# A change to a kernel

A Trainium2 kernel in Tile. Each change is traced through the code before it is run; then its result is given, and at the end why.

## The inputs

From the reference program:

~~~python
D_MODEL = 1024
BATCH = 1
SEQ = 1024
DEPTH = 1
BRANCH_WIDTH = D_MODEL
N_BRANCHES = 3
CHUNK = 128
GMLP_GROUPS = 8
GMLP_GROUP_DIM = BRANCH_WIDTH // GMLP_GROUPS
CONV_WIDTH = 31
XATTN_HEADS = 4
XATTN_HEAD_DIM = BRANCH_WIDTH // XATTN_HEADS
MEM_LEN = 256
OFF_A_U = 0
OFF_A_V = OFF_A_U + BRANCH_WIDTH
OFF_A_G = OFF_A_V + BRANCH_WIDTH
OFF_B_A = OFF_A_G + BRANCH_WIDTH
OFF_B_B = OFF_B_A + BRANCH_WIDTH
OFF_B_G = OFF_B_B + BRANCH_WIDTH
OFF_C_Q = OFF_B_G + BRANCH_WIDTH
OFF_C_G = OFF_C_Q + BRANCH_WIDTH
OFF_MERGE = OFF_C_G + BRANCH_WIDTH
N_IN = OFF_MERGE + N_BRANCHES * D_MODEL
RMS_EPS = 1e-6
LN_EPS = 1e-5
kernel_name = "hybrid_gmlp_conformer_xattn_gated_merge"
_first_inputs = setup_inputs
_narrow_inputs = setup_inputs
~~~

The reference program's inputs, by name, type and shape:

~~~text
x: float32 [1, 1024, 1024]
mem: float32 [1, 256, 1024]
norm_g: float32 [1, 1024]
mem_norm_g: float32 [1, 1024]
w_in: float32 [1, 1024, 11264]
gmlp_ln_g: float32 [1, 1024]
gmlp_ln_b: float32 [1, 1024]
w_s: float32 [1, 8, 128, 128]
b_s: float32 [1, 8, 128]
conv_w: float32 [1, 31, 1024]
conv_b: float32 [1, 1024]
conv_ln_g: float32 [1, 1024]
conv_ln_b: float32 [1, 1024]
w_kv: float32 [1, 1024, 2048]
w_branch: float32 [1, 3, 1024, 1024]
w_out: float32 [1, 1024, 1024]
final_norm_g: float32 [1024]
~~~

## The kernel

This version passes the check below. Parts that the changes do not touch are left out, as marked.

~~~python
from contextlib import ExitStack
import concourse.bass as bass
import concourse.tile as tile
from concourse import mybir
from concourse.masks import make_identity
from concourse._compat import with_exitstack
F32 = mybir.dt.float32
F32R = mybir.dt.float32r
AF = mybir.ActivationFunctionType
ALU = mybir.AluOpType
AX = mybir.AxisListType
PSUM = bass.MemoryType.PSUM
DRAM = bass.MemoryType.DRAM
P = 128
D = 1024
S = 1024
KT = D // P
TT = S // P
H = 512
M = 256
MT = M // P
HEADS = 4
HD = 256
TAPS = 31
PAD = TAPS - 1
RMS_EPS = 1e-6
LN_EPS = 1e-5
BLK_U, BLK_V, BLK_GA, BLK_BA, BLK_BB, BLK_GB, BLK_Q, BLK_GC, BLK_M0 = range(9)
(COL_NORM, COL_MEMN, COL_CLG, COL_CLB, COL_CB, COL_LNG, COL_LNB) = range(0, 56, 8)
# ... lines 30 to 36 stand in the diff
    wpool = ctx.enter_context(tc.tile_pool(name="wpool", bufs=2))
    slots = ctx.enter_context(tc.tile_pool(name="slots", bufs=NSLOT))
    small = ctx.enter_context(tc.tile_pool(name="small", bufs=2))
    dram = ctx.enter_context(tc.tile_pool(name="dram", bufs=1, space=DRAM))
    ps1 = ExitStack()
    bank1 = ps1.enter_context(tc.tile_pool(name="bank1", bufs=8, space=PSUM))
    uid = [0]
    def nm(s):
        uid[0] += 1
        return f"{s}_{uid[0]}"
    def slot(dt=F32, shape=(P, 1024), s="s"):
        return slots.tile(list(shape), dt, tag="slot", name=nm(s))
    def op(shape=(P, 2, H), s="op"):
        return wpool.tile(list(shape), F32R, tag="op", name=nm(s), bufs=NOP)
    def half(s="u"):
        return wpool.tile([P, H], F32, tag="half", name=nm(s), bufs=NHALF)
    def bank(s="b"):
        return bank1.tile([P, H], F32, tag="b", name=nm(s))
    def f(ap):
        return ap.bitcast(F32)
    def split(src, hi, lo):
        A.copy(hi, src)
        V.tensor_tensor(lo, src, f(hi), ALU.subtract)
    def keep(ins):
        tc.keep_in_program_order(ins)
    def raw_load(src, pin=False):
        raw = wpool.tile([P, 1024], F32, tag="raw", name=nm("raw"), bufs=NRAW)
        ins = nc.sync.dma_start(out=raw, in_=src)
        if pin:
            keep(ins)
        return raw
    def wchunk(src, raw=None):
        hi, lo = op((P, 1024), "whi"), op((P, 1024), "wlo")
        split(raw_load(src) if raw is None else raw, hi, lo)
        return hi, lo
    def flat(ps):
        return ps.rearrange("p a b -> p (a b)")
    def rsqrt(a, w):
        s = small.tile([P, w], F32, tag=f"rs_s{w}", name=nm("rs_s"))
        y = small.tile([P, w], F32, tag=f"rs_y{w}", name=nm("rs_y"))
        t = small.tile([P, w], F32, tag=f"rs_t{w}", name=nm("rs_t"))
        A.activation(out=s, in_=a, func=AF.Sqrt)
        V.reciprocal(out=y, in_=s)
        V.tensor_tensor(t, y, y, ALU.mult)
        V.tensor_tensor(t, t, a, ALU.mult)
# ... lines 82 to 102 stand in the diff
        else:
            sq = slot(shape=(P, w), s="sq")
            A.activation(out=sq, in_=src, func=AF.Square)
            V.tensor_tensor(acc_tile, acc_tile, sq, ALU.add)
    def store(dst, src):
        G.dma_start(out=dst, in_=src)
    def load(src, dt=F32, shape=(P, 1024), s="ld", eng=None):
        t = slot(dt, shape, s)
        (eng or (nc.sync if dt == F32 else G)).dma_start(out=t, in_=src)
        return t
    def spill(s, dt=F32, shape=(P, S)):
# ... lines 114 to 159 stand in the diff
    def k_out(e, ps):
        hd, e2 = divmod(e, 2)
        if e2 == 0:
            kks[hd] = slot(F32R, (P, 2, 2, M), "k")
        kk = kks[hd]
        tmp = half("kt")
        V.tensor_tensor(tmp[:, :M], ps[:, :M], mrb, ALU.mult)
        split(tmp[:, :M], kk[:, 0, e2, :], kk[:, 1, e2, :])
        if e2 == 1:
            store(kdram[hd], f(kks.pop(hd)))
    late = []
    xg = [None] * KT
    def x_gain(k):
        v = xr[k][:, :H]
        xg[k] = slot(F32R, (P, 2, H), "xg")
# ... lines 175 to 208 stand in the diff
        V.scalar_tensor_tensor(out=v, in0=v, scalar=c1(COL_NORM, k), in1=rb[:, c * H:(c + 1) * H],
                               op0=ALU.mult, op1=ALU.mult)
# ... lines 211 to 230 stand in the diff
                    k = 2 * c + kk2
                    ws = slice(kk2 * H, (kk2 + 1) * H)
# ... lines 233 to 239 stand in the diff
            tmp = half("vt")
            A.activation(out=tmp, in_=pst[m], func=AF.Copy, scale=mr[:, m:m + 1])
            for hh in range(2):
                hs = slice(hh * HD, (hh + 1) * HD)
                split(tmp[:, hs], vv[hh][:, 0, m, :], vv[hh][:, 1, m, :])
        for hh in range(2):
            store(vdram[hf * 2 + hh], f(vv[hh]))
    T1, T2, T3, T4 = [], [], [], []
    def combine(k):
        b11, b12 = xr[k][:, :H], xr[k][:, H:]
        b21, b22 = xr[k + 4][:, :H], xr[k + 4][:, H:]
        t1, t2 = half("t1"), half("t2")
        for lst, o, x0, x1 in ((T1, t1, b12, b11), (T2, t2, b22, t1), (T3, b12, b22, b12), (T4, b21, b21, t2)):
            V.tensor_tensor(o, x0, x1, ALU.subtract)
            q = slot(F32R, (P, 2, H), "T")
            split(o, q[:, 0, :], q[:, 1, :])
            lst.append(q)
    nx = 0
    vadram = spill("vad", shape=(TT, P, D))
    for th in range(2):
        va = [slot(s="va") for _ in range(4)]
        for ch in range(2):
            pst = [bank() for _ in range(4)]
            for c in range(4):
                hi, lo = wchunk(None, raw_load(wv[ch * 4 + c], True))
                for t in range(4):
                    ts_ = slice(t * P, (t + 1) * P)
                    for kk2 in range(2):
                        k = 2 * c + kk2
                        q = B[k // 4][1][k % 4] if th else xg[k]
                        ws = slice(kk2 * H, (kk2 + 1) * H)
                        for j, (a, w) in enumerate(((0, hi), (1, hi), (0, lo))):
                            T.matmul(pst[t], q[:, a, ts_], w[:, ws], start=(k == 0 and j == 0),
                                     stop=(k == KT - 1 and j == 2))
# ... lines 274 to 284 stand in the diff
                elif i % 2 == 0:
                    x_norm(i // 2, 0)
                    x_norm(i // 2 + 4, 0)
                else:
                    combine(i // 2)
            for t in range(4):
                A.activation(out=va[t][:, ch * H:(ch + 1) * H], in_=pst[t], func=AF.Gelu_apprx_tanh,
                             scale=1.0 if th else xrs[:, t:t + 1])
        mv = small.tile([P, 4, 2], F32, tag="mv", name=nm("mv"))
        for t in range(4):
            st = small.tile([P, 2, 6], F32, tag="st", name=nm("st"))
            for hf in range(2):
                V.bn_stats(out=st[:, hf, :], in_=va[t][:, hf * H:(hf + 1) * H])
            V.bn_aggr(out=mv[:, t, :], in_=st)
        va_a = small.tile([P, 4], F32, tag="vaa", name=nm("va_a"))
        V.tensor_scalar(va_a, mv[:, :, 1], LN_EPS, None, ALU.add)
        vr = rsqrt(va_a, 4)
        vm = small.tile([P, 4], F32, tag="vam", name=nm("va_m"))
        V.scalar_tensor_tensor(out=vm, in0=mv[:, :, 0], scalar=-1.0, in1=vr, op0=ALU.mult, op1=ALU.mult)
        for t in range(4):
            A.activation(out=va[t], in_=va[t], func=AF.Identity, scale=vr[:, t:t + 1], bias=vm[:, t:t + 1])
            store(vadram[th * 4 + t], va[t])
    pend = []
    def prod(ps, w, m, start, stop):
        for k in range(4):
            ks = slice(k * P, (k + 1) * P)
            for j, (a, b) in enumerate(((0, 0), (0, 1), (1, 0))):
                T.matmul(ps, w[:, a, ks], m[k][:, b, :], start=(start and k == 0 and j == 0),
                         stop=(stop and k == 3 and j == 2), skip_group_check=not start)
    def operand(src):
# ... lines 315 to 321 stand in the diff
        V.tensor_tensor(s1, a21, a22, ALU.add)
        V.tensor_tensor(s2, s1, a11, ALU.subtract)
        o11 = operand(a11)
        x, z = bank("x"), bank("z")
        prod(x, o11, B[0][0], True, True)
        p1 = half("p1")
# ... lines 328 to 339 stand in the diff
        prod(x, os2, T2, False, True)
        u2 = half("u2")
        A.copy(u2, x)
        os1 = operand(s1)
        y = bank("y")
        prod(y, os1, T1, True, True)
        os3 = operand(s3)
# ... lines 347 to 352 stand in the diff
        def fin1():
            prod(x, o22, T4, False, True)
        def fin2():
            prod(y, os4, B[1][1], False, True)
            V.tensor_tensor(ca[:, H:], y, u2, ALU.add)
            consume(ca, cb, x)
        pend.extend((fin1, fin2))
    def apply(func):
        def go(ca, cb, x):
            A.activation(out=ca, in_=ca, func=func)
            A.activation(out=cb[:, :H], in_=x, func=func)
            A.activation(out=cb[:, H:], in_=cb[:, H:], func=func)
        return go
    def finish(ca, cb, x):
        A.copy(cb[:, :H], x)
    def kept(fn, then):
        def go(ca, cb, x):
            fn(ca, cb, x)
            then(ca, cb)
        return go
    todo = []
    def pump(n):
        while n and todo:
            try:
                next(todo[0])
                n -= 1
            except StopIteration:
                todo.pop(0)
    cdram = [spill("cd") for _ in range(KT)]
    csum = slot(s="csum")
    def conv(e, g):
        cw = COL_CW + e * TAPS
        a = slot(s="conv") if e else csum
        V.tensor_scalar(a, g, col[:, cw + PAD:cw + PAD + 1], c1(COL_CB, e), ALU.mult, ALU.add)
        yield
        for j in range(PAD):
            n = S - PAD + j
            V.scalar_tensor_tensor(out=a[:, PAD - j:], in0=g[:, :n], scalar=col[:, cw + j:cw + j + 1],
                                   in1=a[:, PAD - j:], op0=ALU.mult, op1=ALU.add)
            yield
        store(cdram[e], a)
        if e:
            V.tensor_tensor(csum, csum, a, ALU.add)
            yield
    def to_dram(dst):
        def go(p):
            def then(ca, cb):
# ... lines 400 to 407 left out
    held = {}
    def hold(key):
        def then(ca, cb):
            held[key] = (ca, cb)
        return then
    def glu(p):
        def then(ca, cb):
# ... lines 415 to 422 left out
        keep(nc.sync.dma_start(out=ws, in_=wst[:, 2 * p:2 * p + 2, :]))
        keep(nc.sync.dma_start(out=bsb.rearrange("p g t -> p (g t)"),
                               in_=bs[:, 2 * p * P:(2 * p + 2) * P].broadcast_to([P, 2 * P])))
        G.affine_select(out=ws, in_=ws, pattern=[[0, 2], [1, P]], compare_op=ALU.is_ge, fill=0.0, base=0,
                        channel_multiplier=-1)
# ... lines 428 to 430 left out
        ps = bank("ws")[:, :2 * P]
# ... lines 432 to 435 left out
    def hold_u(p):
        def then(ca, cb):
# ... lines 438 to 445 left out
    def ugate(p):
        def then(ca, cb):
            ws, bsb = gate.pop(p)
            for i, (c, u) in enumerate(zip((ca, cb), held.pop("u"))):
                V.tensor_tensor(c, c, u, ALU.mult)
                g = 2 * p + i
                va = vas.pop(g, None) or va_load(g)
                for hf in range(2):
                    ps = bank("sp")
                    for t in range(4):
                        T.matmul(ps[:, t * P:(t + 1) * P], va[:, 4 * hf + t, :], ws[:, i, :], start=True, stop=True)
                    ps4 = ps.rearrange("p (a b) -> p a b", b=P)
                    V.scalar_tensor_tensor(out=ps4, in0=ps4, scalar=c1(COL_LNG, g),
                                           in1=bsb[:, i:i + 1, :].broadcast_to([P, 4, P]),
                                           op0=ALU.mult, op1=ALU.add)
                    hs = slice(hf * H, (hf + 1) * H)
                    V.tensor_tensor(c[:, hs], c[:, hs], ps, ALU.mult)
            to_dram(udram)(p)(ca, cb)
        return then
    SUMB = {"1": (0,), "2": (2,), "6": (0, 4, 6), "5": (4, 6), "7": (0, 4), "4": (6,), "3": (0, 2, 4, 6)}
    SUMO = {"1": (0,), "2": (2,), "6": (0, 4, 6), "5": (0, 4), "7": (4, 6), "4": (0, 2, 4, 6), "3": (6,)}
    sdram = {(w, i, j): [dram.tile([P, 2 * H], F32, name=nm("sw")) for _ in range(2)]
             for w in range(2) for i in SUMB for j in range(2)}
    unstored = []
    def flush():
        while unstored:
            store(*unstored.pop(0))
    def wsum(w, i, j):
        t = slot(F32R, s="ws")
        for n, b in enumerate((SUMB, SUMO)[w][i]):
            src = (wb1, wo)[w][b + j]
            if n:
                G.dma_start(out=f(t), in_=src, accum_op=ALU.add)
            else:
                nc.sync.dma_start(out=f(t), in_=src)
                flush()
            yield
        hi = slot(F32R, s="wsh")
        split(f(t), hi, t)
        unstored.extend(((sdram[w, i, j][0], f(hi)), (sdram[w, i, j][1], f(t))))
        yield
    sums = [wsum(w, i, j) for w in range(2) for i in SUMB for j in range(2)]
    def spump(n):
        while n and sums:
            try:
                next(sums[0])
                n -= 1
            except StopIteration:
# ... lines 494 to 499 stand in the diff
        for i, (blk, fn, then) in enumerate((
            (BLK_BB, sig, hold("b")),
            (BLK_BA, finish, glu(p)),
            (BLK_U, gelu, hold_u(p)),
            (BLK_GA, silu, ugate(p)),
            (BLK_GC, silu, to_dram(sgcdram)(p)),
            (BLK_GB, silu, to_dram(sgbdram)(p)),
            (BLK_Q, finish, to_dram(qdram)(p)),
            (BLK_M0, sig, to_dram(gdram[0])(p)),
# ... lines 509 to 525 stand in the diff
    order = [(n, d) for n in (0, 2) for d in range(KT)]
    raws = []
    def fetch(upto):
        for i in range(len(raws), min(upto, len(order))):
            raws.append(raw_load(wbr[order[i][0] // 2, order[i][1]], True))
    def weights(n, d):
# ... lines 532 to 550 stand in the diff
    psum = ctx.enter_context(tc.tile_pool(name="psum", bufs=4, space=PSUM))
    def acc(shape=(P, 2, H)):
        return psum.tile(list(shape), F32, tag="acc", name=nm("acc"))
    def misc():
        return acc()[:, 0, :]
    def proj(n, d, xhi, xlo, between=None):
        hi, lo = ready.pop((n, d), None) or weights(n, d)
        fetch(order.index((n, d)) + 1 + NFETCH)
        ps = acc()
        for k in range(KT):
            if k == 4 and between:
                between()
            ks = slice(k * P, (k + 1) * P)
            for j, (w, m) in enumerate(((hi, xhi), (hi, xlo), (lo, xhi))):
                for hf in range(2):
                    T.matmul(ps[:, hf, :], w[:, ks], m[k][:, hf * H:(hf + 1) * H],
                             start=(k == 0 and j == 0), stop=(k == KT - 1 and j == 2))
        return flat(ps)
    def merge(n, d, between=None):
        g = load(gdram[n][d], s="gate")
        ps = proj(n, d, bhi, blo, between)
        V.tensor_tensor(g, ps, g, ALU.mult)
# ... lines 573 to 575 left out
    def tokens(src, hd, tb, s):
        t = slot(shape=(P, 2, H), s=s)
        for d in range(2):
            nc.sync.dma_start(out=t[:, d, :], in_=src[2 * hd + d][:, tb * H:(tb + 1) * H])
        return t
    def att_q(n):
# ... lines 582 to 585 left out
        for d in range(2):
            qf = wpool.tile([P, H], F32, tag="sum", name=nm("qf"), bufs=NSUM)
            nc.sync.dma_start(out=qf, in_=qdram[2 * hd + d][:, tb * H:(tb + 1) * H])
            split(qf, qh[:, d, :], ql[:, d, :])
        unit[n] = (qh, ql)
    def att_softmax(n):
        q = unit.pop(n)
        kk = kv[n // 2][0]
        ps = acc((P, 4, M))
        for i in range(4):
            for d in range(2):
                for j, (a, b) in enumerate(((0, 0), (1, 0), (0, 1))):
# ... lines 598 to 600 left out
        V.tensor_reduce(out=nmx, in_=ps, axis=AX.X, op=ALU.max)
# ... lines 602 to 604 left out
        for i in range(4):
            A.activation(out=ex[:, i, :], in_=ps[:, i, :], func=AF.Exp, bias=nmx[:, i:i + 1], scale=1.0 / 16.0,
                         accum_out=sm[:, i:i + 1])
        rc = small.tile([P, 4], F32, tag="rc", name=nm("rc"))
        V.reciprocal(out=rc, in_=sm)
# ... lines 610 to 612 left out
    def att_probs(n):
        ex = unit.pop(n)
        ps = acc((P, MT, H))
        for m in range(MT):
            for i in range(4):
                T.transpose(ps[:, m, i * P:(i + 1) * P], ex[:, i, m * P:(m + 1) * P], ident)
        hi = slot(F32R, (P, MT, H), "phi")
        lo = slot(F32R, (P, MT, H), "plo")
        split(ps, hi, lo)
        unit[n] = (hi, lo)
    def att_out(n):
        hd, tb = divmod(n, 2)
        p2 = unit.pop(n)
        vv = kv[hd][1]
        sg = tokens(sgcdram, hd, tb, "sgc")
        ps = acc()
        for d in range(2):
            for m in range(MT):
                for j, (a, b) in enumerate(((0, 0), (0, 1), (1, 0))):
                    T.matmul(ps[:, d, :], vv[:, a, m, d * P:(d + 1) * P], p2[b][:, m, :],
                             start=(m == 0 and j == 0), stop=(m == MT - 1 and j == 2))
        V.tensor_tensor(sg, ps, sg, ALU.mult)
# ... lines 635 to 640 left out
    def events(i):
        for n, at in enumerate(ATT):
# ... lines 643 to 646 left out
        for n, at in enumerate(ATT):
# ... lines 648 to 651 left out
    for e in range(NPRE, KT):
        branch_tile(e, load(udram[e], s="bra"))
        if e == EQ:
            att_q(0)
    merged = [None] * KT
    for d in range(KT):
        merged[d] = merge(0, d, lambda: events(2 * d))
# ... lines 659 to 664 stand in the diff
        if 2 * (e // 2) < NSPILL:
            branch_tile(e, load(brcdram[e], s="brc"))
        else:
            bhi[e] = slot(F32R, s="bhi")
            blo[e] = slot(F32R, s="blo")
            for tb in range(2):
                hs = slice(tb * H, (tb + 1) * H)
                split(unit[2 * (e // 2) + tb][:, e % 2, :], bhi[e][:, hs], blo[e][:, hs])
    cm = []
# ... lines 674 to 680 stand in the diff
    def normed(e):
        V.scalar_tensor_tensor(out=cm[e], in0=cm[e], scalar=c1(COL_CLG, e), in1=crb, op0=ALU.mult, op1=ALU.mult)
        A.activation(out=cm[e], in_=cm[e], func=AF.Silu, bias=c1(COL_CLB, e))
        sg = load(sgbdram[e], s="sgb", eng=G)
        V.tensor_tensor(cm[e], cm[e], sg, ALU.mult)
    for d in range(KT):
        g = merge(2, d, conv_rstd if d == 4 else None)
# ... lines 688 to 704 stand in the diff
                normed(e)
    def swload(w, i, tag):
        r = []
        for j in range(2):
            hl = []
            for v in range(2):
                t = op((P, 1024), "sw") if tag else slot(F32R, s="sw")
                keep(nc.sync.dma_start(out=f(t), in_=sdram[w, i, j][v]))
                hl.append(t)
            r += [(hl[0][:, k * H:(k + 1) * H], hl[1][:, k * H:(k + 1) * H]) for k in range(2)]
        return r
    def top(v, neg=False):
        q = slot(F32R, (P, 2, H), "q")
        if neg:
            A.mul(q[:, 0, :], v, -1.0)
            V.scalar_tensor_tensor(out=q[:, 1, :], in0=v, scalar=-1.0, in1=f(q[:, 0, :]), op0=ALU.mult,
                                   op1=ALU.subtract)
        else:
            split(v, q[:, 0, :], q[:, 1, :])
        return q[:, 0, :], q[:, 1, :]
    def top2(v):
        hi = wpool.tile([P, H], F32R, tag="sum", name=nm("bhi"), bufs=NSUM)
# ... lines 727 to 739 stand in the diff
            g = slot(shape=(P, 2, H), s="gate")
            for v in range(2):
                nc.sync.dma_start(out=g[:, v, :], in_=gdram[1][4 * r + 2 * j + v][:, c * H:(c + 1) * H])
            t += [g[:, 0, :], g[:, 1, :]]
        return t
    def copies(ps, mk):
        r = [mk() for _ in range(4)]
        for o, v in zip(r, ps):
            A.copy(o, v)
        return r
    def blend(r, c, ps, add, o):
        g = gates(r, c)
        for t in range(4):
            v = ps[t]
            if add:
                V.tensor_tensor(add[t], v, add[t], ALU.add)
                v = add[t]
            V.tensor_tensor(g[t], v, g[t], ALU.mult)
# ... lines 758 to 764 left out
    pxy = [acc() for _ in range(4)]
    px, py = [[pxy[2 * i + j][:, v, :] for j in range(2) for v in range(2)] for i in range(2)]
    oprod(px, sw1, o11, True)
    o21 = [top(v) for v in b21]
    t1 = [slot(shape=(P, 2, H), s="t1") for _ in range(2)]
# ... lines 770 to 772 left out
    p1 = [wpool.tile([P, 1024], F32, tag="raw", name=nm("p1"), bufs=NRAW) for _ in range(2)]
    p1 = copies(px, lambda it=iter(range(4)): (lambda k: p1[k // 2][:, (k % 2) * H:(k % 2 + 1) * H])(next(it)))
    oprod(py, sw2, o21, True)
# ... lines 776 to 779 left out
    blend(0, 0, py, p1, ALU.add)
    oprod(px, sw6, o6, False)
    sw5 = swload(0, "5", False)
    o5 = [top(v, True) for v in t1]
    u2 = copies(px, lambda: wpool.tile([P, H], F32, tag="sum", name=nm("u2"), bufs=NSUM))
    oprod(py, sw5, o5, True)
# ... lines 786 to 789 left out
    oprod(px, sw7, o7, False)
    sw4 = swload(0, "4", False)
    for k in range(4):
        V.tensor_tensor(b21[k], b11[k], b21[k], ALU.add)
    o4 = [top(v, True) for v in b21]
    u3 = copies(px, lambda: half("u3"))
    blend(1, 1, py, u3, ALU.subtract)
    oprod(px, sw4, o4, False)
# ... lines 798 to 801 left out
    oprod(py, sw3, o3, False)
    wn = swload(1, "2", False)
    blend(0, 1, py, u2, ALU.add)
    gf = merged
    def gop(v):
        o = op()
        split(v, o[:, 0, :], o[:, 1, :])
        return o[:, 0, :], o[:, 1, :]
    def gop2(v):
        hi = wpool.tile([P, H], F32R, tag="sum", name=nm("ahi"), bufs=NSUM)
        lo = wpool.tile([P, H], F32R, tag="half", name=nm("alo"), bufs=NHALF)
        split(v, hi, lo)
        return hi, lo
    def quad(r, c):
        return [gf[4 * r + k][:, c * H:(c + 1) * H] for k in range(4)]
    def sums4(dst, x0, x1, o=ALU.subtract):
# ... lines 818 to 852 stand in the diff
    o, w = [gop2(v) for v in a12], wn
    wn = swload(1, "6", False)
    yload(0)
    fg = load(fng.broadcast_to([P, D]), s="fg")
    s1 = [slot(shape=(P, 2, H), s="s1") for _ in range(2)]
    s1 = [s1[k // 2][:, k % 2, :] for k in range(4)]
# ... lines 859 to 861 left out
    yadd(0, 0, px)
    oprod(py, o, w, True)
    o, w = [gop(v) for v in a11], wn
    wn = swload(1, "5", False)
    yadd(0, 0, py, 1)
    oprod(px, o, w, False)
    o, w = [gop2(v) for v in s1], wn
    wn = swload(1, "7", False)
    yadd(0, 1, px, 0, ALU.subtract)
    oprod(py, o, w, True)
# ... lines 872 to 874 left out
    yadd(1, 1, py)
    oprod(px, o, w, False)
    o, w = [gop2(v) for v in a22], wn
    wn = swload(1, "3", False)
    yadd(1, 1, px, 1, ALU.subtract)
    oprod(px, o, w, False)
# ... lines 881 to 895 stand in the diff
NPRE = 3
NRDY = 2
NFETCH = 3
NSLOT = 39
NRAW = 3
NOP = 6
# ... lines 902 to 907 stand in the diff
    n = w.shape[1] // P
    return np.ascontiguousarray(w.reshape(KT, P, n, P).transpose(2, 1, 0, 3)).reshape(n, P, KT * P)
def _pack_t(w):
    import numpy as np
    return np.ascontiguousarray(w.reshape(4, 2, P, 2, H).transpose(3, 0, 2, 1, 4)).reshape(8, P, 2 * H)
def _col(v):
    return v.reshape(KT, P).T
def kernel(**inputs):
# ... lines 916 to 920 left out
    mem = i["mem"][0]
    w_in = i["w_in"][0]
    w_kv = i["w_kv"][0]
    conv_w = i["conv_w"][0]
    cw = conv_w.T.reshape(KT, P, TAPS).transpose(1, 0, 2).reshape(P, KT * TAPS)
    vecs = [_col(i[n][0]) for n in ("norm_g", "mem_norm_g", "conv_ln_g", "conv_ln_b", "conv_b", "gmlp_ln_g", "gmlp_ln_b")]
    arrays = {
        "in_xt": x.T.reshape(KT, P, S),
        "in_x": x,
# ... lines 930 to 937 stand in the diff
        "in_wst": i["w_s"][0].transpose(2, 0, 1),
        "in_bs": i["b_s"][0].reshape(1, D),
        "in_cols": np.concatenate(vecs + [cw], axis=1),
        "in_fng": i["final_norm_g"].reshape(1, D),
    }
# ... lines 943 to 945 left out
    out = nc.dram_tensor("out_0", (S, D), F32, kind="ExternalOutput").ap()
    with tile.TileContext(nc) as tc:
        trunk(tc, *args, out)
    r = run_bass_kernel_spmd(nc, [arrays], core_ids=[0])
    return r.results[0]["out_0"].reshape(1, S, D)
~~~

## The check

Each version is built for the chip and then run in the instruction-level simulator with its race detector on. The run must end, and the outputs must be finite and agree with the reference within bounds. A version can fail by a data race, a semaphore race, a deadlock, NaN or inf, wrong values, a read of memory that it has not written, or a refusal by the build. The simulator fills memory that was never written with NaN and refuses most reads of bytes that still belong to an earlier tile. Tile gives a tile its slot at its first write; tiles of one tag take their slots in the order in which the code first writes them, while other ready work may be reordered; a deadlock over slots is found when the kernel is built.

## Change 1, to the kernel above

~~~diff
--- before.py
+++ after.py
@@ -30,7 +30,7 @@
 COL_CW = 56
 NCOL = COL_CW + KT * TAPS
 @with_exitstack
-def trunk(ctx, tc, xt, x, memt, wf, wv, wkf, wkv, wbr, wb1, wo, wst, bs, cols, fng, out):
+def trunk(ctx, tc, xt, x, memt, wf, wv, wkf, wkv, mem, wbr, wb1, wo, wst, bs, cols, fng, out):
     nc = tc.nc
     V, A, G, T = nc.vector, nc.scalar, nc.gpsimd, nc.tensor
     const = ctx.enter_context(tc.tile_pool(name="const", bufs=1))
@@ -82,21 +82,32 @@
         V.tensor_scalar(t, t, -0.5, 1.5, ALU.mult, ALU.add)
         V.tensor_tensor(y, y, t, ALU.mult)
         return y
-    def mean_rsqrt(ssum, n, eps, ps):
-        for i in range(n):
-            T.matmul(ps[:, i:i + 1], ssum[:, i * P:(i + 1) * P], ones[:, 0:1], start=True, stop=True)
+    def mean_rsqrt(ss, n, eps):
         a = small.tile([P, n], F32, tag=f"ms{n}", name=nm("ms"))
-        V.tensor_scalar(a, ps[:, :n], 1.0 / D, eps, ALU.mult, ALU.add)
+        V.tensor_scalar(a, ss, 1.0 / D, eps, ALU.mult, ALU.add)
         return rsqrt(a, n)
-    def spread(r, n, dst, mk):
+    def diagonals(r, n):
+        rh = small.tile([P, n], F32R, tag=f"rh{n}", name=nm("rh"))
+        rl = small.tile([P, n], F32R, tag=f"rl{n}", name=nm("rl"))
+        split(r, rh, rl)
+        groups = []
         for i0 in range(0, n, 4):
             w = min(4, n - i0)
+            dg = wpool.tile([P, 2, 4, P], F32R, tag="op", name=nm("dg"), bufs=NOP)
+            for j, v in enumerate((rh, rl)):
+                V.tensor_tensor(dg[:, j, :w, :], ident[:, None, :].broadcast_to([P, w, P]),
+                                f(v)[:, i0:i0 + w, None].broadcast_to([P, w, P]), ALU.mult)
+            groups.append((i0, w, dg))
+        return groups
+    def spread(groups, dst, mk):
+        for i0, w, dg in groups:
             ps = mk()
-            for i in range(w):
-                dg = small.tile([P, P], F32, tag="dg", name=nm("dg"), bufs=4)
-                V.tensor_scalar(dg, ident, r[:, i0 + i:i0 + i + 1], None, ALU.mult)
-                T.matmul(ps[:, i * P:(i + 1) * P], ones, dg, start=True, stop=True)
+            for j in range(2):
+                T.matmul(ps[:, :w * P], onesr, dg[:, j, :w, :].rearrange("p a b -> p (a b)"), start=(j == 0),
+                         stop=(j == 1))
             A.copy(dst[:, i0 * P:(i0 + w) * P], ps[:, :w * P])
+    def square(src, dst):
+        A.activation(out=src, in_=src, func=AF.Square, accum_out=dst)
     def sumsq(src, acc_tile, first, w):
         if first:
             A.activation(out=acc_tile, in_=src, func=AF.Square)
@@ -114,46 +125,54 @@
         return dram.tile(list(shape), dt, name=nm(s))
     ones = const.tile([P, P], F32, name="ones")
     G.memset(ones, 1.0)
-    onesd = const.tile([P, P], F32, name="onesd")
-    G.memset(onesd, 1.0 / D)
+    onesd = const.tile([P, P], F32R, name="onesd")
+    onesr = const.tile([P, P], F32R, name="onesr")
     ident = const.tile([P, P], F32, name="ident")
     make_identity(nc, ident)
     col = const.tile([P, NCOL], F32, name="col")
     A.dma_start(out=col, in_=cols)
     def c1(base, k):
         return col[:, base + k:base + k + 1]
-    ahead = []
-    def kv_ahead(n):
-        i = len(ahead)
-        while i < min(n, 2 * KT):
-            t = slot(s="kvraw")
-            keep(nc.sync.dma_start(out=t, in_=wkf[i] if i < KT else wkv[i - KT]))
-            ahead.append(t)
-            i += 1
-    ahead.append(slot(s="kvraw"))
     mraw = [slot(shape=(P, 4, M), s="mraw") for _ in range(2)]
-    keep(nc.sync.dma_start(out=ahead[0][:, :H], in_=wkf[0][:, :H]))
-    keep(nc.sync.dma_start(out=mraw[0][:, :2, :], in_=memt[0][:, :2, :]))
-    keep(nc.sync.dma_start(out=mraw[0][:, 2:, :], in_=memt[0][:, 2:, :]))
-    keep(nc.sync.dma_start(out=ahead[0][:, H:], in_=wkf[0][:, H:]))
-    keep(nc.sync.dma_start(out=mraw[1], in_=memt[1]))
-    kv_ahead(2)
+    kraw = [slot(s="kvraw") for _ in range(KT)]
     xr = [None] * KT
+    def sload(dst, src):
+        keep(nc.sync.dma_start(out=dst, in_=src))
+    def kload(i, v=slice(0, 2 * H)):
+        sload(kraw[i][:, v], wkf[i][:, v])
+    def mload(j):
+        v = slice(2 * (j % 2), 2 * (j % 2) + 2)
+        sload(mraw[j // 2][:, v, :], memt[j // 2][:, v, :])
     def x_load(k):
         xr[k] = slot(s="xr")
-        keep(nc.sync.dma_start(out=xr[k], in_=xt[k]))
+        sload(xr[k], xt[k])
+    kload(0, slice(0, H))
+    mload(0)
+    kload(0, slice(H, 2 * H))
+    for j in range(1, 4):
+        mload(j)
+        kload(j)
+    mtok = [slot(s="mtok") for _ in range(MT)]
+    kload(4)
+    for t in range(MT):
+        sload(mtok[t], mem[t * P:(t + 1) * P, :])
+    warm = bank("warm")
+    for _ in range(NWARM):
+        T.matmul(warm[:, :P], ones, ones, start=True, stop=True)
+    A.copy(onesr, ones)
+    A.mul(onesd, ones, 1.0 / D)
     mhi2 = [slot(F32R, (P, 4, M), "mhi") for _ in range(2)]
     mlo2 = [slot(F32R, (P, 4, M), "mlo") for _ in range(2)]
     mhi = [mhi2[k // 4][:, k % 4, :] for k in range(KT)]
     mlo = [mlo2[k // 4][:, k % 4, :] for k in range(KT)]
-    for k in range(KT):
+    def mem_gain(k):
         src = mraw[k // 4][:, k % 4, :]
         A.activation(out=mhi[k], in_=src, func=AF.Copy, scale=c1(COL_MEMN, k))
         V.scalar_tensor_tensor(out=mlo[k], in0=src, scalar=c1(COL_MEMN, k), in1=f(mhi[k]),
                                op0=ALU.mult, op1=ALU.subtract)
     mrb = const.tile([P, M], F32, name="mrb")
-    xsum = slot(s="xsum")
-    kv_ahead(3)
+    mss = small.tile([P, MT], F32, tag="mss", name="mss", bufs=1)
+    xss = small.tile([P, TT], F32, tag="xss", name="xss", bufs=1)
     kdram = [spill("kd", F32, (P, 2, 2, M)) for _ in range(HEADS)]
     vdram = [spill("vd", F32, (P, 2, MT, HD)) for _ in range(HEADS)]
     kks = {}
@@ -175,34 +194,51 @@
         A.activation(out=xg[k][:, 0, :], in_=v, func=AF.Copy, scale=c1(COL_NORM, k))
         V.scalar_tensor_tensor(out=xg[k][:, 1, :], in0=v, scalar=c1(COL_NORM, k), in1=f(xg[k][:, 0, :]),
                                op0=ALU.mult, op1=ALU.subtract)
-    for e in range(KT):
-        kv_ahead(e + NAHEAD)
-        x_load(e)
-        if e:
-            hi, lo = wchunk(None, ahead[e])
-        else:
-            hi, lo = op((P, 1024), "whi"), op((P, 1024), "wlo")
-            for v in (slice(0, H), slice(H, 2 * H)):
-                split(ahead[0][:, v], hi[:, v], lo[:, v])
-        ps = bank()
-        for k in range(KT):
-            ks = slice(k * P, (k + 1) * P)
-            for j, (w, m) in enumerate(((hi, mhi), (hi, mlo), (lo, mhi))):
-                T.matmul(ps[:, :M], w[:, ks], m[k], start=(k == 0 and j == 0), stop=(k == KT - 1 and j == 2))
-        late.append((e, ps))
-        if e == 0:
-            msum = slot(s="msum")[:, :M]
-            for k in range(KT):
-                sumsq(mraw[k // 4][:, k % 4, :], msum, k == 0, M)
-        if e == E0:
-            mr = mean_rsqrt(msum, MT, RMS_EPS, bank())
-        if e == E1:
-            spread(mr, MT, mrb, bank)
-        if e >= E1:
-            while late:
-                k_out(*late.pop(0))
-        if e >= XLAG:
-            x_gain(e - XLAG)
+    vraw = [None] * KT
+    def v_load(i):
+        if i < KT:
+            vraw[i] = slot(s="kvraw")
+            sload(vraw[i], wkv[i])
+    for g in range(2):
+        pst = [bank() for _ in range(4)]
+        for j in range(4):
+            i = 4 * g + j
+            if i == 0:
+                hi, lo = op((P, 1024), "whi"), op((P, 1024), "wlo")
+                for kk2 in range(2):
+                    v = slice(kk2 * H, (kk2 + 1) * H)
+                    split(kraw[0][:, v], hi[:, v], lo[:, v])
+                    mem_gain(kk2)
+            else:
+                hi, lo = wchunk(None, kraw[i])
+                if g == 0:
+                    mem_gain(2 * j)
+                    mem_gain(2 * j + 1)
+            for kk2 in range(2):
+                k = 2 * j + kk2
+                for e in range(4):
+                    ks = slice(kk2 * H + e * P, kk2 * H + (e + 1) * P)
+                    for n, (w, m) in enumerate(((hi, mhi), (hi, mlo), (lo, mhi))):
+                        T.matmul(pst[e][:, :M], w[:, ks], m[k], start=(k == 0 and n == 0),
+                                 stop=(k == KT - 1 and n == 2))
+            if i < 3:
+                kload(5 + i)
+            x_load(i)
+            if i >= 5:
+                v_load(i - 5)
+            if i == 3:
+                for t in range(MT):
+                    square(mtok[t], mss[:, t:t + 1])
+                mr = mean_rsqrt(mss, MT, RMS_EPS)
+                mdg = diagonals(mr, MT)
+            if i == 5:
+                spread(mdg, mrb, bank)
+            if i >= 4:
+                x_gain(i - 4)
+            if i >= 6:
+                for _ in range(2):
+                    k_out(*late.pop(0))
+        late.extend((4 * g + e, pst[e]) for e in range(4))
     B = [[[None] * 4 for _ in range(2)] for _ in range(2)]
     def x_norm(k, c):
         v = xr[k][:, c * H:(c + 1) * H]
@@ -211,20 +247,24 @@
         q = slot(F32R, (P, 2, H), "B")
         split(v, q[:, 0, :], q[:, 1, :])
         B[k // 4][c][k % 4] = q
-    nsq = 0
+    xtok = {}
+    def xt_load(t):
+        xtok[t] = slot(s="xtok")
+        sload(xtok[t], x[t * P:(t + 1) * P, :])
     def squares(n):
-        nonlocal nsq
-        for k in range(nsq, min(nsq + n, KT)):
-            sumsq(xr[k], xsum, k == 0, S)
-            nsq = k + 1
+        for _ in range(n):
+            t = min(xtok)
+            square(xtok.pop(t), xss[:, t:t + 1])
+            if t + NRAW < TT:
+                xt_load(t + NRAW)
     for hf in range(2):
         pst = [bank() for _ in range(MT)]
         for c in range(4):
-            kv_ahead(KT + hf * 4 + c + NAHEAD)
-            hi, lo = wchunk(None, ahead[KT + hf * 4 + c])
             i = hf * 4 + c
-            if i < XLAG:
-                x_gain(KT - XLAG + i)
+            hi, lo = wchunk(None, vraw[i])
+            v_load(i + 3)
+            if i < 4:
+                x_gain(4 + i)
             for m in range(MT):
                 ms = slice(m * P, (m + 1) * P)
                 for kk2 in range(2):
@@ -233,7 +273,13 @@
                     for j, (a, w) in enumerate(((mhi, hi), (mlo, hi), (mhi, lo))):
                         T.matmul(pst[m], a[k][:, ms], w[:, ws], start=(k == 0 and j == 0),
                                  stop=(k == KT - 1 and j == 2))
-            if i >= SQ0:
+            if i < 2:
+                for _ in range(2):
+                    k_out(*late.pop(0))
+            if i == 1:
+                for t in range(NRAW):
+                    xt_load(t)
+            if i >= 3:
                 squares(1)
         vv = [slot(F32R, (P, 2, MT, HD), "v") for _ in range(2)]
         for m in range(MT):
@@ -274,11 +320,13 @@
                 i = ch * 4 + c
                 if th == 0:
                     if i == 0:
-                        squares(KT)
-                        xrs = mean_rsqrt(xsum, TT, RMS_EPS, bank())
+                        squares(3)
+                        xrs = mean_rsqrt(xss, TT, RMS_EPS)
+                        xdg = diagonals(xrs, TT)
+                    elif i == 1:
                         rb = slot(s="rb")
-                        spread(xrs, TT, rb, bank)
-                    else:
+                        spread(xdg, rb, bank)
+                    if i >= 1:
                         for _ in range(2 if i == 7 else 1):
                             x_norm(nx, 1)
                             nx += 1
@@ -315,7 +363,7 @@
         o = op()
         split(src, o[:, 0, :], o[:, 1, :])
         return o
-    def pair(blk, p, consume):
+    def pair(blk, p, consume, last=False):
         r0, r1 = raw_load(wf[blk, 2 * p]), raw_load(wf[blk, 2 * p + 1])
         a11, a12, a21, a22 = r0[:, :H], r0[:, H:], r1[:, :H], r1[:, H:]
         s1, s2, s3, s4 = [wpool.tile([P, H], F32, tag="sum", name=nm("sum"), bufs=NSUM) for _ in range(4)]
@@ -328,12 +376,15 @@
         A.copy(p1, x)
         if pend:
             pend.pop(0)()
-        o12 = operand(a12)
+        ca, cb = slot(s="ca"), slot(s="cb")
+        def second():
+            o12 = operand(a12)
+            prod(z, o12, B[1][0], True, True)
+            V.tensor_tensor(ca[:, :H], z, p1, ALU.add)
         V.tensor_tensor(s3, a11, a21, ALU.subtract)
         V.tensor_tensor(s4, a12, s2, ALU.subtract)
-        prod(z, o12, B[1][0], True, True)
-        ca, cb = slot(s="ca"), slot(s="cb")
-        V.tensor_tensor(ca[:, :H], z, p1, ALU.add)
+        if not last:
+            second()
         if pend:
             pend.pop(0)()
         os2 = operand(s2)
@@ -347,6 +398,8 @@
         prod(x, os3, T3, False, True)
         u3 = half("u3")
         A.copy(u3, x)
+        if last:
+            second()
         V.tensor_tensor(cb[:, H:], y, u3, ALU.add)
         o22 = operand(a22)
         os4 = operand(s4)
@@ -494,6 +547,11 @@
                 sums.pop(0)
                 if not sums:
                     flush()
+    bhi, blo = [None] * KT, [None] * KT
+    def branch_tile(e, val):
+        bhi[e] = slot(F32R, s="bhi")
+        blo[e] = slot(F32R, s="blo")
+        split(val, bhi[e], blo[e])
     bra = {}
     sig, silu, gelu = apply(AF.Sigmoid), apply(AF.Silu), apply(AF.Gelu_apprx_tanh)
     for p in range(4):
@@ -509,17 +567,20 @@
             (BLK_M0 + 2, sig, to_dram(gdram[2])(p)),
             (BLK_M0 + 1, sig, to_dram(gdram[1])(p)),
         )):
-            if p == 3 and i == 9:
+            if p == 3 and i == 8:
                 for e in range(NPRE):
                     bra[e] = load(udram[e], s="bra")
             if i == 2:
                 spatial_load(p)
             spump(1)
-            pair(blk, p, kept(fn, then))
+            if (p, i) == (3, 9):
+                for e in range(NPRE):
+                    branch_tile(e, bra[e])
+            pair(blk, p, kept(fn, then), (p, i) == (3, 9))
             if i == 3:
                 for g in range(2 * p, 2 * p + NVA):
                     vas[g] = va_load(g)
-            pump(PUMP[i])
+            pump(PUMP[i] if (p, i) != (3, 8) else 1)
             spump(SPUMP)
     spump(10 ** 6)
     ready = {}
@@ -532,19 +593,12 @@
         i = order.index((n, d))
         fetch(i + 1)
         return wchunk(None, raws[i])
-    bhi, blo = [None] * KT, [None] * KT
-    def branch_tile(e, val):
-        bhi[e] = slot(F32R, s="bhi")
-        blo[e] = slot(F32R, s="blo")
-        split(val, bhi[e], blo[e])
     kv = {}
     def kv_load(hd):
         kv[hd] = (load(kdram[hd], F32R, (P, 2, 2, M), "k"), load(vdram[hd], F32R, (P, 2, MT, HD), "v"))
     for d in range(NRDY):
         ready[0, d] = weights(0, d)
     pend.pop(0)()
-    for e in range(NPRE):
-        branch_tile(e, bra[e])
     kv_load(0)
     pend.pop(0)()
     ps1.close()
@@ -659,6 +713,13 @@
         events(2 * d + 1)
         pump(PUMPA)
     pump(10 ** 6)
+    csr = wchunk(None, csum)
+    def tokmean(v):
+        ps = acc()
+        for hf in range(2):
+            for j in range(2):
+                T.matmul(ps[:, hf, :], onesd, v[j][:, hf * H:(hf + 1) * H], start=(j == 0), stop=(j == 1))
+        return ps
     for d in range(NRDY):
         ready[2, d] = weights(2, d)
     for e in range(KT):
@@ -674,7 +735,18 @@
     csq = crb = crs = None
     def conv_rstd():
         nonlocal crs
-        crs = mean_rsqrt(csq, TT, LN_EPS, misc())
+        ps = flat(tokmean(wchunk(None, csq)))
+        a, s, y = slot(s="ca"), slot(s="cs"), slot(s="crb")
+        for hf in range(2):
+            v = slice(hf * H, (hf + 1) * H)
+            V.tensor_scalar(a[:, v], ps[:, v], LN_EPS, None, ALU.add)
+            A.activation(out=s[:, v], in_=a[:, v], func=AF.Sqrt)
+            V.reciprocal(out=y[:, v], in_=s[:, v])
+            V.tensor_tensor(s[:, v], y[:, v], y[:, v], ALU.mult)
+            V.tensor_tensor(s[:, v], s[:, v], a[:, v], ALU.mult)
+            V.tensor_scalar(s[:, v], s[:, v], -0.5, 1.5, ALU.mult, ALU.add)
+            V.tensor_tensor(y[:, v], y[:, v], s[:, v], ALU.mult)
+        crs = y
     def center(e):
         V.tensor_tensor(cm[e], cm[e], csum, ALU.subtract)
         sumsq(cm[e], csq, e == 0, S)
@@ -688,17 +760,13 @@
         V.tensor_tensor(merged[d], merged[d], g, ALU.add)
         if d == 0:
             cm = [load(cdram[e], s="cm", eng=G) for e in range(KT)]
-            ps = acc()
-            for hf in range(2):
-                T.matmul(ps[:, hf, :], onesd, csum[:, hf * H:(hf + 1) * H], start=True, stop=True)
-            A.copy(csum, flat(ps))
+            A.copy(csum, flat(tokmean(csr)))
             csq = slot(s="csq")
         if d < 4:
             center(2 * d)
             center(2 * d + 1)
         if d == 4:
-            crb = slot(s="crb")
-            spread(crs, TT, crb, misc)
+            crb = crs
             normed(0)
         elif d > 4:
             for e in range(3 * d - 14, min(3 * d - 11, KT)):
@@ -727,13 +795,14 @@
         lo = wpool.tile([P, H], F32R, tag="half", name=nm("blo"), bufs=NHALF)
         split(v, hi, lo)
         return hi, lo
-    def oprod(ps, a, w, start):
+    def oprod(ps, a, w, start, fine=None):
         for t in range(4):
             ts_ = slice(t * P, (t + 1) * P)
-            for k in range(4):
-                for j, (i, n) in enumerate(((0, 0), (1, 0), (0, 1))):
-                    T.matmul(ps[t], a[k][i][:, ts_], w[k][n], start=(start and k == 0 and j == 0),
-                             stop=(k == 3 and j == 2), skip_group_check=not start)
+            for v in ((slice(0, M), slice(M, H)) if t == fine else (slice(0, H),)):
+                for k in range(4):
+                    for j, (i, n) in enumerate(((0, 0), (1, 0), (0, 1))):
+                        T.matmul(ps[t][:, v], a[k][i][:, ts_], w[k][n][:, v], start=(start and k == 0 and j == 0),
+                                 stop=(k == 3 and j == 2), skip_group_check=not start)
     def gates(r, c):
         t = []
         for j in range(2):
@@ -818,35 +887,48 @@
         for d, u, v in zip(dst, x0, x1):
             V.tensor_tensor(d, u, v, o)
     ys = [None] * TT
-    fs = small.tile([P, TT, 2], F32, tag="fs", name="fs", bufs=1)
+    fs = small.tile([P, TT, 3], F32, tag="fs", name="fs", bufs=1)
+    fa = small.tile([P, TT, 2], F32, tag="fa", name="fa", bufs=1)
+    fr = small.tile([P, TT, 4], F32, tag="fr", name="fr", bufs=1)
     def yload(r):
         for t in range(4 * r, 4 * r + 4):
             ys[t] = slot(s="y")
             keep(nc.sync.dma_start(out=ys[t], in_=x[t * P:(t + 1) * P, :]))
     def yadd(r, c, ps, last=0, o=ALU.add):
-        cs = slice(c * H, (c + 1) * H)
         for t in range(4):
-            i = 4 * r + t
-            v = ys[i][:, cs]
-            V.tensor_tensor(v, v, ps[t], o)
-            if last:
-                sq = wpool.tile([P, 1024], F32, tag="raw", name=nm("fsq"), bufs=NRAW)
-                A.activation(out=sq[:, :H], in_=v, func=AF.Square, accum_out=fs[:, i, c:c + 1])
-                V.tensor_tensor(v, v, fg[:, cs], ALU.mult)
-            if last == 2:
-                a = small.tile([P, 1], F32, tag="fa", name=nm("fa"))
-                V.tensor_tensor(a, fs[:, i, 0:1], fs[:, i, 1:2], ALU.add)
-                V.tensor_scalar(a, a, 1.0 / D, RMS_EPS, ALU.mult, ALU.add)
-                rr = rsqrt(a, 1)
-                rows = slice(i * P, (i + 1) * P)
-                if i == 3:
-                    A.activation(out=ys[i][:, H:], in_=ys[i][:, H:], func=AF.Copy, scale=rr)
-                    A.dma_start(out=out[rows, H:], in_=ys[i][:, H:])
-                    V.tensor_scalar(ys[i][:, :H], ys[i][:, :H], rr, None, ALU.mult)
-                    nc.sync.dma_start(out=out[rows, :H], in_=ys[i][:, :H])
-                else:
-                    A.activation(out=ys[i], in_=ys[i], func=AF.Copy, scale=rr)
-                    nc.sync.dma_start(out=out[rows, :], in_=ys[i])
+            ypart(4 * r + t, c, c * H, (c + 1) * H, ps[t], last, o=o)
+            if last == 2 and t:
+                yend(4 * r + t - 1)
+        if last == 2:
+            yend(4 * r + 3)
+    def ypart(i, c, x0, x1, p, last, n=0, o=ALU.add):
+        v = ys[i][:, x0:x1]
+        V.tensor_tensor(v, v, p, o)
+        if last:
+            q = c + n
+            sq = wpool.tile([P, 1024], F32, tag="raw", name=nm("fsq"), bufs=NRAW)
+            A.activation(out=sq[:, :x1 - x0], in_=v, func=AF.Square, accum_out=fs[:, i, q:q + 1])
+            V.tensor_tensor(v, v, fg[:, x0:x1], ALU.mult)
+            if last == 1:
+                V.tensor_scalar(fa[:, i, 0:1], fs[:, i, q:q + 1], 1.0 / D, RMS_EPS, ALU.mult, ALU.add)
+            else:
+                d = fa[:, i, 1:2] if last == 2 else fa[:, i, 0:1]
+                V.tensor_scalar(d, fs[:, i, q:q + 1], 1.0 / D, fa[:, i, 0:1], ALU.mult, ALU.add)
+    def yend(i):
+        m, s, y, t, rr = fa[:, i, 1:2], *[fr[:, i, j:j + 1] for j in range(4)]
+        A.activation(out=s, in_=m, func=AF.Sqrt)
+        V.reciprocal(out=y, in_=s)
+        V.scalar_tensor_tensor(out=t, in0=y, scalar=m, in1=y, op0=ALU.mult, op1=ALU.mult)
+        V.tensor_scalar(t, t, -0.5, 1.5, ALU.mult, ALU.add)
+        V.tensor_tensor(rr, y, t, ALU.mult)
+        rows = slice(i * P, (i + 1) * P)
+        w = {3: 640, 2: 640, 1: 640}.get(i, 0)
+        v = ys[i]
+        if w:
+            V.tensor_scalar(v[:, :w], v[:, :w], rr, None, ALU.mult)
+            nc.sync.dma_start(out=out[rows, :w], in_=v[:, :w])
+        A.activation(out=v[:, w:], in_=v[:, w:], func=AF.Copy, scale=rr)
+        (A if i == 3 else nc.sync).dma_start(out=out[rows, w:], in_=v[:, w:])
     a11, a12, a21, a22 = quad(0, 0), quad(1, 0), quad(0, 1), quad(1, 1)
     o = [gop(v) for v in a11]
     oprod(px, o, w, True)
@@ -881,15 +963,17 @@
     sums4(a12, a12, a11, ALU.add)
     o, w = [gop(v) for v in a12], wn
     yadd(1, 0, px, 2)
-    oprod(py, o, w, False)
-    yadd(0, 1, py, 2)
+    oprod(py, o, w, False, 3)
+    for t in range(3):
+        ypart(t, 1, H, 2 * H, py[t], 2)
+        if t:
+            yend(t - 1)
+    ypart(3, 1, H, H + M, py[3][:, :M], 3)
+    yend(2)
+    ypart(3, 1, H + M, 2 * H, py[3][:, M:], 2, 1)
+    yend(3)
 SPUMP = 2
 NVA = 2
-SQ0 = 8
-E0 = 2
-E1 = 4
-XLAG = 4
-NAHEAD = 5
 NSPILL = 2
 ATT = (1, 3, 5, 7, 9, 11, 12, 13)
 EQ = 7
@@ -902,6 +986,7 @@
 NSUM = 4
 NHALF = 4
 PUMPA = 8
+NWARM = 10
 PUMP = (6, 4, 6, 3, 6, 8, 6, 6, 5, 7)
 def _pack_f(w):
     import numpy as np
@@ -930,8 +1015,9 @@
         "in_memt": mem.T.reshape(2, 4, P, M).transpose(0, 2, 1, 3),
         "in_wf": _pack_f(w_in).reshape(11, KT, P, KT * P),
         "in_wv": _pack_t(w_in[:, D:2 * D]),
-        "in_wkf": _pack_f(w_kv[:, :D]),
+        "in_wkf": _pack_f(w_kv[:, :D]).reshape(2, 4, P, 4, 2, P).transpose(0, 3, 2, 4, 1, 5).reshape(KT, P, KT * P),
         "in_wkv": _pack_t(w_kv[:, D:]),
+        "in_mem": mem,
         "in_wbr": np.stack([_pack_f(i["w_branch"][0][n]) for n in (0, 2)]),
         "in_wb1": _pack_t(i["w_branch"][0][1]),
         "in_wo": _pack_t(i["w_out"][0]),
~~~

### Trace

1. Hunks in order.
   - `trunk` gains `mem`; `in_mem` follows `in_wkv` in the arrays.
   - `mean_rsqrt` takes sums already reduced. `diagonals` writes `dg` tiles in tag "op". `spread` runs one wide F32R matmul pair per group into `mk()`. `square` is new.
   - `onesd` becomes F32R, and `onesr`, also F32R, is new. The preamble loads `kraw`, `mraw`, `mtok`, and runs a `warm` bank.
   - The K projection becomes two groups of four banks, with `spread` at `i == 5` and `k_out` from `i >= 6`.
   - The V loop gets `vraw`, the remaining `k_out` calls and the `xtok` squares.
   - In the `th` loop, `diagonals` runs at i=0 and `spread` at i=1.
   - `pair` gains `last`; `branch_tile` moves earlier.
   - Conv statistics go through `tokmean` with F32R operands.
   - `oprod` gains `fine`; `yadd` splits into `ypart` and `yend`, with tiles `fs`, `fa`, `fr`.
   - `in_wkf` is repacked.

2. `mem`. The signature order is `wkf, wkv, mem, wbr`, and the dictionary order is `in_wkf, in_wkv, in_mem, in_wbr`. The lines building `args` are left out, but the positions agree.

3. `in_wkf` repack. Is slice `kk2 * H + e * P` of `kraw[4g+j]` the block for k = 2j+kk2, e' = 4g+e? `_pack_f` gives [e', p, (k, c)]. The reshape is [g, e, p, j, kk2, c], and `transpose(0, 3, 2, 4, 1, 5)` gives [g, j, p, kk2, e, c], so the row offset is kk2·512 + e·128. It matches.

4. Constants. `A.copy(onesr, ones)` and `A.mul(onesd, ones, 1.0 / D)` write both matrices before `spread` or `tokmean` reads them, and 1/1024 is exact in any reduced mantissa. The `warm` matmuls read `ones`, set by the memset. `warm` is never read, so it releases after its tenth matmul.

5. `diagonals` in tag "op". The shape (P, 2, 4, P) is 1024 words, equal to the other "op" tiles, and `NOP = 6`. Could it block?
   - For `mr`: i=3 has hi, lo, then dg; i=4 has hi, lo; i=5 has hi as the sixth and lo as the seventh. The seventh takes the slot of i=3's hi, whose matmuls are already issued.
   - The reader of dg precedes i=6, so this tag does not close a cycle by itself.
   - For `xrs`: two hi/lo pairs plus two dg make six, and the reader is at i=1.
   - With w=2 only `dg[:, j, :2, :]` is written, and only that is read.

6. PSUM banks in the K projection. `bank1` has `bufs=8`, every tile is [P, 512] F32, one 2 KiB bank, all of tag "b". The Trainium skill's PSUM page gives eight banks per partition, so the pool is the whole memory. First writes by hand:
   - `warm`: bank 0, released after its matmuls.
   - g=0, i=0: `pst[0..3]` are written at k=0, four banks. They accumulate through i=3. After the j loop, `late.extend(...)` stores (0..3, pst).
   - g=1, i=4: `pst = [bank() for _ in range(4)]`, and all four are first written at k=0 in `for e in range(4)`. With three unused banks and `warm`'s, that fills all eight.
   - i=5: `spread(mdg, mrb, bank)` runs `ps = mk()`, a ninth tile of the tag, written by `T.matmul(ps[:, :w * P], onesr, ...)`.
   Which bank is free for that ninth tile?

7. Release of g=0's banks. Their only reader is `k_out`: `V.tensor_tensor(tmp[:, :M], ps[:, :M], mrb, ALU.mult)`. It is called at `if i >= 6: for _ in range(2): k_out(*late.pop(0))`, so at i=6 for e 0 and 1, and at i=7 for e 2 and 3. Each call reads `mrb`. Who writes `mrb`? Only `A.copy(dst[:, ...], ps[:, :w * P])` inside the same `spread`. That copy needs the matmul into the ninth tile.

8. Release of g=1's banks. They accumulate through i=7 (`stop=(k == KT - 1 and n == 2)`) and are then put in `late`. They are read by `k_out` in the V loop at i=0 and i=1, again with `mrb`. So neither group has a reader that can finish without `mrb`.

9. Does reordering open the ring? The scheduler may move ready work, but the edges are data. The spread matmul needs a slot, a slot needs some `k_out` to finish, `k_out` needs `mrb`, `mrb` needs the copy, and the copy needs the spread matmul. The ninth tile could come ahead of g=1's banks only if its first write came earlier, yet tiles of one tag are first written in code order, and i=4's matmuls precede i=5's `spread`. `warm`'s bank is already consumed by `pst[3]` of g=1. The removed code had at most five one-bank accumulators with index up to `E1 = 4` beside the statistic banks, so a bank remained there. Here the ring stays closed.

10. Is a smaller count possible? `pst[e][:, :M]` uses only 256 of 512 columns, but a tile takes a whole bank and has a slot of its own, so nothing is shared. Four plus four is exactly eight live.

11. The `th` loop's `spread(xdg, rb, bank)`: four accumulators and two spread banks are six, and `rb` gates none of the accumulators' `xg` products in that pass. This one closes.

12. Tail. `ypart(3, ..., last=3)` writes `fs` column 1 and updates `fa[..., 0]`; the next call writes column 2 of three and `fa[..., 1]`; `yend(3)` then reads it. Column 0 of `fa` comes from the `last == 1` call at c=0 for rows 0 to 3. For rows 4 to 7, the (1, 1) call with `last` 1 precedes the (1, 0) call with `last` 2. In `oprod`, `fine` on the last call has `start` false, so no bits are cleared between halves. `yadd` calls `ypart`, defined after it but before any call.

13. Weighing. Dtypes, names and packing trace clean. The bank ring of steps 6 to 9 holds on every schedule and is met early, before any output exists. The forecast is that slot assignment stops with the `spread` bank waiting for a `k_out` that waits on `mrb`, a deadlock found while the kernel is built.

Verdict before the run: it deadlocks (chance of passing: 4 in 100).

### Result

The version deadlocked.

~~~text
DeadlockException: Deadlock detected!
Tile b_61_369 (needed by I-370, InstMatmult from kernel.py::106) is waiting for a slot of tag 'b' of pool 'bank1' (bufs=8); all of that tag's slots are held by b_26_135, b_27_136, b_28_137, b_29_138, b_49_300, b_50_301, b_51_302, b_52_303.
If the tiles on a line above must be live at the same time, raise bufs= for their tag or give some of them another tag.
  line 1033, in kernel: with tile.TileContext(nc) as tc:
~~~

## Trying a fix

Steps 6 to 9 found it: `b_61_369` is the `spread` bank at i=5, `b_26_135` to `b_29_138` are group 0's accumulators, and `b_49_300` to `b_52_303` are group 1's. The spread must precede group 1's first writes; i=3, right after `diagonals`, supplies that.

~~~diff
--- before.py
+++ after.py
@@ -232,5 +232,5 @@
                 mr = mean_rsqrt(mss, MT, RMS_EPS)
                 mdg = diagonals(mr, MT)
-            if i == 5:
+            if i == 3:
                 spread(mdg, mrb, bank)
             if i >= 4:
~~~

At i=3 the pool holds four accumulators and at most `warm`, so the spread bank fits. Its copy waits only for the token statistics, and its bank and `warm`'s then complete group 1's four. The first two `k_out` calls can free banks with `mrb` written. The main remaining risk is the slot tag near the last `pair`, where `branch_tile` now comes early against 39 slots; pending `fin1` and `fin2` need no new slot, so it probably closes. Chance of passing: 77 in 100.

The patched version passed the check.

The pass confirms that spreading before group 1 opens the ring. The patch cures it and keeps the change, giving up the two iterations between `diagonals` and `spread`. "must precede" is too strong: releasing any one group 0 bank before the spread at i=5, by a reader that does not need `mrb`, would also do. The copy does not wait "only for the token statistics": its matmul also reads `onesr`. The `fin2` argument guessed at `to_dram`'s left-out lines.

## Why change 1 failed

The deciding rule is Tile's: each live tile holds one slot, and tiles of one tag are first written in code order, so a ring over slots stands on every schedule. Before the change, `spread(mr, MT, mrb, bank)` ran at `E1`, with at most five accumulators waiting on `mrb`, and a bank stayed free.

On a chip. The build stops while the instructions are being ordered, so no program exists and nothing reaches a chip.

The trace in hindsight. Steps 6 to 9 decided it: four plus four tiles fill `bufs=8`, and `spread` asks for a ninth whose result frees the others. The listed holders match that count.

One detail was not needed: which of the eight holders took `warm`'s bank is not shown, and the count needs only that `warm` no longer holds one. The message bears out step 9's answer that reordering does not open the ring.

Step 2 rested on the left-out `args` lines. The build that deadlocked did not test the closings in steps 11 and 12; the patched version keeps those lines and passed, though no run tested them alone. The trace named no second fault, and none appeared once the ring was open.

To carry over. When a change keeps several tiles of one tag waiting on a result, here PSUM accumulators on a statistic, count the live tiles of the tag at the point where that result takes its own slot, and check that a slot is free there or that some holder can be released without the result.
